# A change to a kernel

A Trainium2 kernel in Tile. Each change is traced through the code before it is run; then its result is given, and at the end why.

## The inputs

From the reference program:

~~~python
D_MODEL = 1024
BATCH = 1
SEQ = 512
DEPTH = 2
CHUNK = 64
HEAD_DIM = 128
EPS = 1e-6
N_HEADS_A = 4
A_WIDTH = N_HEADS_A * HEAD_DIM
IDX_HEADS = 8
IDX_DIM = 64
IDX_TOPK_MAX = 256
N_HEADS_B = 4
GLA_DK = 64
GLA_DV = 128
GLA_GATE_RANK = 16
GLA_TAU = 16.0
B_WIDTH = N_HEADS_B * GLA_DV
N_HEADS_C = 8
C_WIDTH = N_HEADS_C * HEAD_DIM
SB_QBLOCK = 128
ROPE_THETA = 500000.0
ROPE_FRACTION = 4
D_FF = 4 * D_MODEL
N_EVEN = (DEPTH + 1) // 2
N_ODD = DEPTH // 2
AB_SIZES = (
    A_WIDTH, A_WIDTH, A_WIDTH,
    IDX_HEADS * IDX_DIM, IDX_DIM, IDX_HEADS,
    N_HEADS_B * GLA_DK, N_HEADS_B * GLA_DK,
    B_WIDTH,
    GLA_GATE_RANK,
    B_WIDTH,
)
AB_PROJ = sum(AB_SIZES)
kernel_name = "hybrid_dsa_gla_stickbreak_encoder"
_drawn_inputs = setup_inputs
def setup_inputs(seed: int = 0) -> dict:
    key = jax.random.key(seed)
    ks = jax.random.split(key, 16)
    f32 = jnp.float32
    def w(k, shape, fan_in):
        return jax.random.normal(k, shape, f32) * fan_in ** -0.5
    def gain(k, shape):
        return 1.0 + 0.02 * jax.random.normal(k, shape, f32)
    return {
        "x": jax.random.normal(ks[0], (BATCH, SEQ, D_MODEL), f32),
        "g_mix": gain(ks[1], (DEPTH, D_MODEL)),
        "g_ffn": gain(ks[2], (DEPTH, D_MODEL)),
        "w_in_ab": w(ks[3], (N_EVEN, D_MODEL, AB_PROJ), D_MODEL),
        "gq_a": gain(ks[4], (N_EVEN, HEAD_DIM)),
        "gk_a": gain(ks[5], (N_EVEN, HEAD_DIM)),
        "w_gate_up": w(ks[6], (N_EVEN, GLA_GATE_RANK, N_HEADS_B * GLA_DK), GLA_GATE_RANK),
        "b_gate": 0.1 * jax.random.normal(ks[7], (N_EVEN, N_HEADS_B * GLA_DK), f32),
        "g_gla": gain(ks[8], (N_EVEN, GLA_DV)),
        "w_out_ab": w(ks[9], (N_EVEN, A_WIDTH + B_WIDTH, D_MODEL), A_WIDTH + B_WIDTH),
        "w_in_c": w(ks[10], (N_ODD, D_MODEL, 3 * C_WIDTH), D_MODEL),
        "gq_c": gain(ks[11], (N_ODD, HEAD_DIM)),
        "gk_c": gain(ks[12], (N_ODD, HEAD_DIM)),
        "w_out_c": w(ks[13], (N_ODD, C_WIDTH, D_MODEL), C_WIDTH),
        "w_up": w(ks[14], (DEPTH, D_MODEL, D_FF), D_MODEL),
        "w_down": w(ks[15], (DEPTH, D_FF, D_MODEL), D_FF),
    }
def setup_inputs(seed=0):
    import zlib
    import numpy as np
    out = dict(_drawn_inputs(seed))
    spreads = {}
    factors = {'gq_a': 8.0, 'gk_a': 8.0, 'b_gate': 2.892, 'g_gla': 5.989, 'gq_c': 8.0, 'gk_c': 8.0}
    for name, (base, spread) in spreads.items():
        noise = np.random.default_rng([zlib.crc32(name.encode()), seed]).standard_normal(out[name].shape)
        drawn = base * np.exp(spread * noise) if base else spread * noise
        out[name] = __import__('jax').numpy.asarray(drawn.astype(out[name].dtype))
    for name, factor in factors.items():
        out[name] = (out[name] * factor).astype(out[name].dtype)
    return out
~~~

## The kernel

This version passes the check below. Parts that the changes do not touch are left out, as marked.

~~~python
import bisect
import math
from contextlib import ExitStack, contextmanager
import numpy as np
import concourse.bass as bass
import concourse.tile as tile
from concourse import mybir
from concourse._compat import with_exitstack
F = mybir.dt.float32
R = mybir.dt.float32r
U8 = mybir.dt.uint8
AF = mybir.ActivationFunctionType
OP = mybir.AluOpType
AX = mybir.AxisListType
P = 128
D = 1024
S = 512
NT = S // P
KT = D // P
DFF = 4 * D
EPS = 1e-6
NEG = -1.0e30
FMIN = -3.4028234663852886e38
TOPK = 128
HA = 4
IH = 8
ID = 64
HB = 4
DK = 64
HC = 8
TAU = 16.0
CHUNK = 64
THETA = 500000.0
O_QA, O_KA, O_VA, O_IQ, O_IK, O_IW, O_QB, O_KB, O_VB, O_GL, O_OG = (
    0, 512, 1024, 1536, 2048, 2112, 2120, 2376, 2632, 3144, 3160)
ROOM = {"sl": 67, "bank": 8, "raw": 3, "whi": 3, "wlo": 3}
RESERVE = {"sl": 14, "bank": 2}
WINDOW = {"sl": 400, "bank": 200}
EVAC = 0
START = {1: (0,), 2: (2,), 3: (1,), 4: (3,)}
LATER = 500
AHEAD = 100000
WARM = 26
LEVELS = [1, 2, 4, 8, 16, 32, 64, 128, 256]
def plan():
    out = []
    def tm(w, c0):
        for k in range(0, KT, 2):
            out.append(("tm", w, k, c0))
    def fm(w, c0, k0=0, nk=KT):
        out.append(("fm", w, k0, c0, nk))
    def mlp(layer):
        for half in range(2):
            for f in range(16):
                fm(("w_up", layer), (half * 16 + f) * P)
            for d in range(KT):
                for q in range(2):
                    fm(("w_down", layer), d * P, half * 16 + q * 8)
    ab = ("w_in_ab", 0)
    out.append(("misc",))
    fm(ab, O_QB)
    fm(ab, O_QB + P)
    fm(ab, O_KB)
    fm(ab, O_KB + P)
    tm(ab, O_IQ)
    tm(ab, O_VB)
    tm(ab, O_KA)
    for i in range(4):
        fm(ab, O_OG + i * P)
    tm(ab, O_QA)
    tm(ab, O_VA)
    for half in (4, 0):
        for d in range(0, KT, 2):
            out.append(("fm2", ("w_out_ab", 0), half, d * P))
    mlp(0)
    c = ("w_in_c", 0)
    fm(c, 0)
    fm(c, D)
    tm(c, 2 * D)
    for h in range(1, HC):
        if h == 4:
            tm(c, 2 * D + 512)
        fm(c, h * P)
        fm(c, D + h * P)
    for half in (0, 4):
        for d in range(0, KT, 2):
            out.append(("fm2", ("w_out_c", 0), half, d * P))
    mlp(1)
    return out
def const_tables():
    def rope(d, width):
        rot = d // 4
        half = rot // 2
        inv = np.power(np.float32(THETA), -np.arange(half, dtype=np.float32) * np.float32(2.0) / np.float32(rot)).astype(np.float32)
        ang = (np.arange(S, dtype=np.float32)[:, None] * inv[None, :]).astype(np.float32)
        c = np.cos(ang.astype(np.float64)).astype(np.float32)
        s = np.sin(ang.astype(np.float64)).astype(np.float32)
        cc = np.concatenate([c, c], 1).reshape(NT, P, rot).transpose(1, 0, 2).reshape(P, -1)
        ss = np.concatenate([-s, s], 1).reshape(NT, P, rot).transpose(1, 0, 2).reshape(P, -1)
        return cc, ss
# ... lines 101 to 112 left out
class Program:
    LATENCY = 0.14
    TO_TENSOR = 0.27
    FROM_TENSOR = 0.2
    def __init__(self, nc, reserve, window):
        self.nc, self.reserve, self.window = nc, reserve, window
        self.room = {}
        self.ops, self.shift = [], 0
        self.touched, self.users = {}, {}
        self.vector, self.scalar, self.gpsimd, self.tensor, self.sync = (
            Engine(self, e) for e in ("vector", "scalar", "gpsimd", "tensor", "sync"))
    @contextmanager
    def ahead(self, n):
        self.shift += n
        yield
        self.shift -= n
    def add(self, engine, name, call, outs, ins):
        i = len(self.ops)
        deps = set()
        for a, write in [(a, True) for a in outs] + [(a, False) for a in ins]:
            box = self.box(a)
            old = self.touched.setdefault(a.tensor.name, [])
            for other, was_write, j in old:
                if (write or was_write) and j != i and all(o[0] < c[1] and c[0] < o[1] for o, c in zip(other, box)):
                    deps.add(j)
            if write:
                old[:] = [x for x in old if not all(c[0] <= o[0] and o[1] <= c[1] for o, c in zip(x[0], box))]
            old.append((box, write, i))
        tiles = {}
        for a in outs + ins:
            tag = getattr(a.tensor, "tag", None)
            if tag is not None:
                tiles[a.tensor.name] = tag
                self.room[tag] = a.tensor.tag_meta.bufs
        for t in tiles:
            self.users[t] = self.users.get(t, 0) + 1
        frees = engine in ("vector", "scalar") and any(a.space == bass.MemoryType.PSUM for a in ins)
        self.ops.append(dict(engine=engine, call=call, deps=deps, tiles=tiles,
                             prio=i - self.shift - (EVAC if frees else 0),
                             cost=self.cost(engine, name, outs, ins), dma=name == "dma_start" and max(math.prod(a.shape) for a in outs) / 83000))
    @staticmethod
    def box(a):
        pitch, parts = a.ap[0]
        first, column = divmod(a.offset, pitch) if pitch else (0, 0)
        if a.space == bass.MemoryType.PSUM or not pitch:
            return (0, 128), (0, 1 << 30)
        low = column + sum(min(0, st * (n - 1)) for st, n in a.ap[1:])
        high = column + sum(max(0, st * (n - 1)) for st, n in a.ap[1:])
        return (first, first + parts), (low, high + 1)
    def cost(self, engine, name, outs, ins):
        out = outs[0]
        n = max(math.prod(a.shape[1:]) for a in outs + ins)
        if name == "dma_start":
            return 0.45 if engine == "sync" else 1.04
        if engine == "tensor":
            n = math.prod(out.shape[1:])
            if ins[0].dtype == R:
                return max(n / 2400 + 0.0025, 0.107)
            return max(n / 1200, 0.107) if name == "transpose" else max(n / 600, 0.16)
        psum = any(a.space == bass.MemoryType.PSUM for a in ins)
        if engine == "scalar":
            small = sum(1 for a in ins[1:] + outs[1:])
            return 0.00084 * n + (0.05 if psum else 0.09) + 0.093 * small + (4.2 if name == "silu" else 0)
        if engine == "vector":
            fast = not psum and (name in ("memset", "tensor_copy", "tensor_scalar"))
            return 0.065 + n * (0.00052 if fast else 0.00104)
        return 0.1 + n * (0.0009 if name == "memset" else 0.0023)
    def issue(self):
        ops = self.ops
        after = [[] for _ in ops]
        left = [0] * len(ops)
        for i, op in enumerate(ops):
            left[i] = len(op["deps"])
            for d in op["deps"]:
                after[d].append(i)
        est = [0.0] * len(ops)
        engines = ("tensor", "scalar", "vector", "gpsimd", "sync")
        free = {e: 0.0 for e in engines}
        avail = {e: set() for e in engines}
        for i, op in enumerate(ops):
            if not left[i]:
                avail[op["engine"]].add(i)
        places = {tag: [0.0] * n for tag, n in self.room.items()}
        users = dict(self.users)
        placed, tile_end = set(), {}
        dma_free, first, done = 0.0, 0, [False] * len(ops)
        order = []
        def need(i):
            when = est[i]
            want = {}
            for t, tag in ops[i]["tiles"].items():
                if t not in placed:
                    want[tag] = want.get(tag, 0) + 1
# ... lines 206 to 212 left out
        for _ in ops:
            best = None
            for e in engines:
# ... lines 216 to 222 left out
                best = (t, e, i)
            if best is None:
                raise RuntimeError(f"no instruction can be issued; first left: {first} {ops[first]}, places {places}")
            t, e, i = best
            op = ops[i]
            avail[e].remove(i)
            done[i] = True
            order.append(i)
            free[e] = end = t + op["cost"]
            op["at"] = t
            if op["dma"]:
                dma_free = max(dma_free, end + 1.4) + op["dma"]
                end = dma_free + 0.6
            for tile_, tag in op["tiles"].items():
                if tile_ not in placed:
                    placed.add(tile_)
                    places[tag].pop(0)
                tile_end[tile_] = max(tile_end.get(tile_, 0.0), end)
                users[tile_] -= 1
                if not users[tile_]:
                    bisect.insort(places[tag], tile_end[tile_] + self.TO_TENSOR)
            for j in after[i]:
                to = ops[j]["engine"]
                lat = (self.LATENCY if e != "tensor" != to else
                       self.TO_TENSOR if e != "tensor" else self.FROM_TENSOR if to != "tensor" else 0.0)
                est[j] = max(est[j], end + lat)
                left[j] -= 1
                if not left[j]:
                    avail[ops[j]["engine"]].add(j)
            while first < len(ops) and done[first]:
                first += 1
        self.makespan = max(free.values())
        for i in order:
            ops[i]["ins"] = ops[i]["call"]()
class Engine:
    def __init__(self, program, name):
        self.program, self.name = program, name
    def __getattr__(self, what):
        fn = getattr(getattr(self.program.nc, self.name), what)
        def record(*args, **kw):
            aps = [a for a in args if hasattr(a, "tensor")]
            outs, ins = aps[:1], aps[1:]
            for k, a in kw.items():
                if hasattr(a, "tensor"):
                    (outs if k == "accum_out" else ins).append(a)
            self.program.add(self.name, what, lambda: fn(*args, **kw), outs, ins)
        return record
@with_exitstack
def body(ctx: ExitStack, tc, xT, wch, wgu, small, table, masks, out, tap=None):
    PSUM = bass.MemoryType.PSUM
    prog = Program(tc.nc, RESERVE, WINDOW)
    V, A, G, T, Y = prog.vector, prog.scalar, prog.gpsimd, prog.tensor, prog.sync
    const = ctx.enter_context(tc.tile_pool(name="const", bufs=1))
    wpool = ctx.enter_context(tc.tile_pool(name="wpool", bufs=3))
    slots = ctx.enter_context(tc.tile_pool(name="slots", bufs=1))
    tiny = ctx.enter_context(tc.tile_pool(name="tiny", bufs=1))
    psum = ctx.enter_context(tc.tile_pool(name="psum", bufs=1, space=PSUM))
    def sl(dt=F, shape=(P, S)):
        return slots.tile(list(shape), dt, name="sl", tag="sl", bufs=ROOM["sl"])
    def acc_bank(shape=(P, S)):
        return psum.tile(list(shape), F, name="bank", tag="bank", bufs=ROOM["bank"])
    def ps_bank(shape=(P, S)):
        return psum.tile(list(shape), F, name="bank", tag="bank", bufs=ROOM["bank"])
    def tn(w, name, bufs=2):
        return tiny.tile([P, w], F, name=name, tag=name, bufs=bufs)
    tc.nc.scalar.preload_act_table_set("natural_log_exp_and_others")
    tbl = const.tile([P, table.shape[1]], F, name="tbl")
    mkf = slots.tile([P, masks.shape[1]], F, name="sl", tag="sl", bufs=ROOM["sl"])
    mk = const.tile([P, masks.shape[1]], U8, name="mk")
    sm = const.tile([P, small.shape[1]], F, name="sm")
    wg = const.tile([80, 2 * P], F, name="wg")
    h = [const.tile([P, S], F, name=f"h{k}") for k in range(KT)]
    with prog.ahead(AHEAD):
        Y.dma_start(sm, small)
    G.dma_start(tbl, table)
# ... lines 298 to 306 left out
    rc = const.tile([P, 3, P], R, name="rc")
    V.tensor_copy(rc, tbl[:, 0:3 * P].rearrange("p (a b) -> p a b", a=3))
    identR, triR, chunkR = rc[:, 0], rc[:, 1], rc[:, 2]
    ones = const.tile([P, P], F, name="ones")
    eps1 = const.tile([P, 1], F, name="eps1")
# ... lines 312 to 315 left out
    b_gate, g_gla = sm[:, 32:34], sm[:, 34:35]
    gq_c, gk_c = sm[:, 35:36], sm[:, 36:37]
    gq_col, gk_col = sm[:, 37:38], sm[:, 38:39]
    gq_a, gk_a = sm[:, 39:71], sm[:, 71:103]
    def split(src, hi, lo, scale=None):
        if scale is None:
            A.activation(hi, src, AF.Copy)
            V.tensor_tensor(lo, src, hi.bitcast(F), OP.subtract)
        else:
            A.activation(hi, src, AF.Copy, scale=scale)
            V.scalar_tensor_tensor(lo, src, scale, hi.bitcast(F), OP.mult, OP.subtract)
    order = plan()
    ready = {}
    state = {"next": 0, "got": 0}
    def load(i):
        raw = wpool.tile([P, 1024], F, name="raw", tag="raw", bufs=ROOM["raw"])
        hi = wpool.tile([P, 1024], R, name="whi", tag="whi", bufs=ROOM["whi"])
        lo = wpool.tile([P, 1024], R, name="wlo", tag="wlo", bufs=ROOM["wlo"])
        ready[i] = (hi, lo)
        if i < 2:
            return [(raw[:, c:c + 512], wch[i][:, c:c + 512], hi[:, c:c + 512], lo[:, c:c + 512]) for c in (0, 512)]
        with prog.ahead(AHEAD):
            Y.dma_start(raw, wch[i])
        with prog.ahead(AHEAD if i > 2 else 0):
            split(raw, hi, lo)
    def weights():
        i = state["got"]
        state["got"] += 1
        while state["next"] <= min(i + 2, len(order) - 1):
            load(state["next"])
            state["next"] += 1
        return ready.pop(i)
    def mm3(dst, lh, rh, first, last):
        (lhi, llo), (rhi, rlo) = lh, rh
        T.matmul(dst, lhi, rhi, start=first, stop=False, skip_group_check=True)
        T.matmul(dst, lhi, rlo, start=False, stop=False, skip_group_check=True)
        T.matmul(dst, llo, rhi, start=False, stop=last, skip_group_check=True)
    def proj_fm(act, dst, first=True, last=True):
        hi, lo = weights()
        for k in range(8):
            c = slice(k * P, k * P + P)
            mm3(dst, (hi[:, c], lo[:, c]), (act[k][0], act[k][1]), first and k == 0, last and k == 7)
    def proj_fm2(act, dsts):
        hi, lo = weights()
        for j, dst in enumerate(dsts):
            for k in range(4):
                c = slice((j * 4 + k) * P, (j * 4 + k) * P + P)
                mm3(dst, (hi[:, c], lo[:, c]), act[k], k == 0, k == 3)
    def proj_tm(n, tts):
        banks = {t: acc_bank() for t in tts}
        for kk in range(0, KT, 2):
            hi, lo = weights()
            for k in range(2):
                c = slice(k * S, k * S + S)
                nh, nl = n[kk + k]
                for t in tts:
                    ts = slice(t * P, t * P + P)
                    mm3(banks[t], (nh[:, ts], nl[:, ts]), (hi[:, c], lo[:, c]),
                        kk + k == 0, kk + k == KT - 1)
        return banks
    def norm_in(k, gain, n):
        nh, nl = sl(R), sl(R)
        split(h[k], nh, nl, gain[:, k:k + 1])
        n[k] = (nh, nl)
    def sum_squares(ks, acc, engine):
        for k in ks:
            if k == 0:
                A.activation(acc, h[k], AF.Square)
            else:
                sq = sl()
                A.activation(sq, h[k], AF.Square)
                engine.tensor_tensor(acc, acc, sq, OP.add)
    def rsqrt(v, w, mk_tile):
        y, t = mk_tile(), mk_tile()
        A.activation(y[:, :w], v, AF.Ln)
        A.activation(y[:, :w], y[:, :w], AF.Exp, scale=-0.5)
        A.activation(t[:, :w], y[:, :w], AF.Square)
        V.scalar_tensor_tensor(t[:, :w], v, -0.5, t[:, :w], OP.mult, OP.mult)
        V.scalar_tensor_tensor(y[:, :w], t[:, :w], 1.5, y[:, :w], OP.add, OP.mult)
        return y
    def column_sums(x):
        xh, xl = sl(R), sl(R)
        split(x, xh, xl)
        pb = ps_bank()
        T.matmul(pb, onesR, xh, start=True, stop=False)
        T.matmul(pb, onesR, xl, start=False, stop=True)
        return pb
    def mean_fm(acc):
        pb = column_sums(acc)
        v = sl()
        V.tensor_scalar(v, pb, 1.0 / D, EPS, OP.mult, OP.add)
        return v
    def mean_tm(acc):
        pb = ps_bank()
        for t in range(NT):
            T.matmul(pb[:, t:t + 1], acc[:, t * P:t * P + P], ones[:, 0:1], start=True, stop=True,
                     skip_group_check=True)
        v = tn(NT, "vt")
        V.tensor_scalar(v, pb[:, :NT], 1.0 / D, EPS, OP.mult, OP.add)
        return v
    def mlp(n, acc, nxt):
        v = mean_fm(acc)
        r2, t = sl(), sl()
        A.activation(r2, v, AF.Ln)
        A.activation(r2, r2, AF.Exp, scale=-1.0)
        V.scalar_tensor_tensor(t, v, -1.0, r2, OP.mult, OP.mult)
        V.scalar_tensor_tensor(r2, t, 2.0, r2, OP.add, OP.mult)
        for half in range(2):
            act = []
            for f in range(16):
                dst = acc_bank()
                proj_fm(n, dst)
                a = sl()
                ah, al = sl(R), sl(R)
                A.activation(a, dst, AF.Relu)
                V.tensor_tensor(a, a, a, OP.mult)
                split(a, ah, al)
                act.append((ah, al))
            for d in range(KT):
                dst = acc_bank()
                proj_fm(act[:8], dst, True, False)
                proj_fm(act[8:], dst, False, True)
                a = sl()
                V.tensor_tensor(a, dst, r2, OP.mult)
                V.tensor_tensor(h[d], h[d], a, OP.add)
                if half == 1:
                    nxt(d)
    def transpose4(dst, srcs):
        for i, s in enumerate(srcs):
            T.transpose(dst[:, i * P:i * P + P], s, ident)
    def weighted(dst, v, pT):
        for i in range(NT):
            mm3(dst[:, i * P:], v[i], pT[i], i == 0, i == NT - 1)
    def turn(p):
        res = []
        for i in range(NT):
            pt = ps_bank()
            for j in range(i, NT):
                T.transpose(pt[:, (j - i) * P:(j - i + 1) * P], p[j][:, i * P:i * P + P], ident)
            w = (NT - i) * P
            ph, pl = sl(R), sl(R)
            split(pt[:, :w], ph[:, :w], pl[:, :w])
            res.append((ph[:, :w], pl[:, :w]))
        return res
    V.memset(ones, 1.0)
    onesR = const.tile([P, P], R, name="ones_r")
    V.tensor_copy(onesR, ones)
    bank = ps_bank()
    for _ in range(WARM):
        T.matmul(bank[:, 0:P], onesR, onesR, start=True, stop=True, skip_group_check=True)
    n = {}
    acc = sl()
    parts = [load(0), load(1)]
    state["next"] = 2
    for k in range(KT):
        for i in START.get(k, ()):
            raw, src, hi, lo = parts[i // 2][i % 2]
            with prog.ahead(AHEAD):
                Y.dma_start(raw, src)
            split(raw, hi, lo)
        with prog.ahead(AHEAD):
            Y.dma_start(h[k], xT[:, k])
# ... lines 478 to 484 left out
    rF = rsqrt(vf, S, sl)
    bank = acc_bank()
# ... lines 487 to 492 left out
    A.activation(mi, pt.rearrange("p (t c) -> p t c", t=NT), AF.Copy)
    def rope(x4, cos, sin, t1):
        V.tensor_tensor(t1, x4[:, :, ::-1, :], sin, OP.mult)
        V.tensor_tensor(x4, x4, cos, OP.mult)
        V.tensor_tensor(x4, x4, t1, OP.add)
    def tabI(tb, t):
        return tb[:, t].rearrange("p (two c) -> p two c", two=2)[:, None].to_broadcast([P, IH, 2, 8])
    qb, kb = [], []
    for dst, sc_ in ((qb, DK ** -0.5), (kb, 1.0)):
# ... lines 502 to 514 left out
        A.activation(g2, g2, AF.Exp, scale=-1.0)
        A.activation(g2, g2, AF.Ln, bias=1.0)
# ... lines 517 to 522 left out
    rt = tiny.tile([P, NT, 2, 8], F, name="rt_ik")
# ... lines 524 to 537 left out
        A.activation(iqs[t], iq_ps[t], AF.Copy, scale=rT[:, t:t + 1])
    sc = {}
    for t in (1, 2, 3):
        nk = (t + 1) * P
        q4 = iqs[t].rearrange("p (h c) -> p h c", h=IH)
        rt = tiny.tile([P, IH, 2, 8], F, name="rt_iq", bufs=2)
# ... lines 544 to 667 left out
    def qk_heads(gain, gain_col):
        ct, st = (sl()[:, 0:P].rearrange("p (t c) -> p t c", t=NT) for _ in range(2))
        V.tensor_tensor(ct, cosA, gain[:, None, :].to_broadcast([P, NT, 32]), OP.mult)
        V.tensor_tensor(st.rearrange("p t (two c) -> p t two c", two=2), sinA.rearrange("p t (two c) -> p t two c", two=2),
                        gain.rearrange("p (two c) -> p two c", two=2)[:, None, ::-1, :].to_broadcast([P, NT, 2, 16]),
                        OP.mult)
        banks = proj_tm(n, range(NT))
        ssq = tn(NT * HA, "ssq")
        for t in range(NT):
            sq = sl()
            for hh in range(HA):
                c = slice(hh * P, hh * P + P)
                A.activation(sq[:, c], banks[t][:, c], AF.Square, accum_out=ssq[:, t * HA + hh:t * HA + hh + 1])
        v = tn(NT * HA, "vqk")
        V.scalar_tensor_tensor(v.rearrange("p (t h) -> p t h", t=NT), ssq.rearrange("p (t h) -> p t h", t=NT), 1.0 / P,
                               evT[:, :, None].to_broadcast([P, NT, HA]), OP.mult, OP.add)
        rho = rsqrt(v, NT * HA, lambda: tn(NT * HA, "rho", 4))
        res = {}
        for t in range(NT):
            x = sl()
            for hh in range(HA):
                c = slice(hh * P, hh * P + P)
                A.activation(x[:, c], banks[t][:, c], AF.Copy, scale=rho[:, t * HA + hh:t * HA + hh + 1])
            x4 = x.rearrange("p (h c) -> p h c", h=HA)[:, :, 0:32].rearrange("p h (two c) -> p h two c", two=2)
            tab = lambda tb: tb[:, t].rearrange("p (two c) -> p two c", two=2)[:, None].to_broadcast([P, HA, 2, 16])
            r1 = tiny.tile([P, HA, 2, 16], F, name="rt_a", bufs=2)
            rope(x4, tab(ct), tab(st), r1)
            res[t] = x
        fmh = []
        for hh in range(HA):
            pt = ps_bank()
            transpose4(pt, [res[t][:, hh * P:hh * P + P] for t in range(NT)])
            xh, xl = sl(R), sl(R)
            split(pt, xh, xl, gain_col)
            fmh.append((xh, xl))
        return fmh
    kT = qk_heads(gk_a, gk_col)
    og = const.tile([P, HB, S], F, name="og")
    for i in range(HB):
        bank = acc_bank()
        proj_fm(n, bank)
        V.tensor_tensor(og[:, i], bank, rF, OP.mult)
    def silu():
        ins = tc.nc.scalar.activation(og, og, AF.Silu)
        tc.nc.scalar.preload_act_table_set("natural_log_exp_and_others")
        return ins
    prog.add("scalar", "silu", silu, [og], [og])
    oT = {}
    for p in range(2):
        ad = []
        for t in range(2):
            ah, al = sl(R), sl(R)
            split(att[p][t], ah, al)
            ad.append((ah, al))
        for hh in range(2):
            head = 2 * p + hh
            bank = acc_bank()
            segs = []
            for i in range(NT):
                c = slice((i % 2) * 256 + hh * P, (i % 2) * 256 + hh * P + P)
                segs.append((i, i * P, P, (ad[i // 2][0][:, c], ad[i // 2][1][:, c])))
            x128, x256 = off128[p, hh], off256[p, hh]
            segs.append((0, P, P, (x128[0][:, 0:P], x128[1][:, 0:P])))
            segs.append((2, 3 * P, P, (x128[0][:, P:2 * P], x128[1][:, P:2 * P])))
            segs.append((0, 2 * P, 2 * P, (x256[0][:, 0:256], x256[1][:, 0:256])))
            segs.append((1, 2 * P, 2 * P, (x256[0][:, 256:512], x256[1][:, 256:512])))
            segs.sort(key=lambda z: z[0])
            c = slice(head * P, head * P + P)
            for si, (i, t0, w, a2) in enumerate(segs):
                mm3(bank[:, t0:t0 + w], (vb[i][0][:, c], vb[i][1][:, c]), a2, si == 0, si == len(segs) - 1)
            os_, sq = sl(), sl()
            A.activation(os_, bank, AF.Copy)
            A.activation(sq, bank, AF.Square)
            pb = column_sums(sq)
            A.activation(sq, pb, AF.Ln, scale=1.0 / P, bias=eps1)
            A.activation(sq, sq, AF.Exp, scale=-0.5)
            V.scalar_tensor_tensor(os_, os_, g_gla, sq, OP.mult, OP.mult)
            V.tensor_tensor(os_, os_, og[:, head], OP.mult)
            oh, ol = sl(R), sl(R)
            split(os_, oh, ol)
            oT[HA + head] = (oh, ol)
    qT = qk_heads(gq_a, gq_col)
    va_ps = proj_tm(n, range(NT))
    va = {}
    for t in range(NT):
        vh, vl = sl(R), sl(R)
        split(va_ps[t], vh, vl, rT[:, t:t + 1])
        va[t] = (vh, vl)
    scale = P ** -0.5
    for hh in range(HA):
        pr = {}
        for t in range(NT):
            nk = (t + 1) * P
            ts = slice(t * P, t * P + P)
            z = ps_bank()
            zz = z[:, :nk]
            mm3(zz, (qT[hh][0][:, ts], qT[hh][1][:, ts]), (kT[hh][0][:, :nk], kT[hh][1][:, :nk]), True, False)
            T.matmul(zz, identR, sel[t], start=False, stop=True, skip_group_check=True)
            mx, den = tn(1, "mx", 4), tn(1, "den", 4)
            V.tensor_reduce(mx, zz, AX.X, OP.max)
            V.tensor_scalar(mx, mx, -scale, None, OP.mult)
            e = sl()
            A.activation(e[:, :nk], zz, AF.Exp, scale=scale, bias=mx, accum_out=den)
            V.reciprocal(den, den)
            V.tensor_scalar(e[:, :nk], e[:, :nk], den, None, OP.mult)
            pr[t] = e
        pT = turn(pr)
        bank = acc_bank()
        c = slice(hh * P, hh * P + P)
        weighted(bank, {i: (va[i][0][:, c], va[i][1][:, c]) for i in range(NT)}, pT)
        oh, ol = sl(R), sl(R)
        split(bank, oh, ol)
        oT[hh] = (oh, ol)
    def out_proj(oT, halves, gain):
        n, acc = {}, sl()
        for hi_, half in enumerate(halves):
            for d in range(0, KT, 2):
                banks = [acc_bank(), acc_bank()]
                proj_fm2([oT[half + k] for k in range(4)], banks)
                for j in range(2):
                    V.tensor_tensor(h[d + j], h[d + j], banks[j], OP.add)
                    if hi_ == 1:
                        norm_in(d + j, gain, n)
                        sum_squares([d + j], acc, G)
        return n, acc
    n2, acc2 = out_proj(oT, (4, 0), g_ffn[0])
    n1, acc1 = {}, sl()
    def into_layer1(d):
        norm_in(d, g_mix[1], n1)
        sum_squares([d], acc1, G)
    mlp(n2, acc2, into_layer1)
    n = n1
    vt = mean_tm(acc1)
    rT = rsqrt(vt, NT, lambda: tn(NT, "rt", 4))
    evF = mean_fm(acc1)
    V.tensor_scalar(evF, evF, EPS, None, OP.mult)
    def qk_c(gain, extra):
        bank = acc_bank()
        proj_fm(n, bank)
        x, sq = sl(), sl()
        A.activation(x, bank, AF.Copy, scale=extra)
        A.activation(sq, bank, AF.Square)
        pb = column_sums(sq)
        v = sl()
        V.scalar_tensor_tensor(v, pb, 1.0 / P, evF, OP.mult, OP.add)
        rho = rsqrt(v, S, sl)
        V.scalar_tensor_tensor(x, x, gain, rho, OP.mult, OP.mult)
        xh, xl = sl(R), sl(R)
        split(x, xh, xl)
        return xh, xl
    oT = {}
    v = {}
    def v_c(grp):
        banks = proj_tm(n, range(NT))
        for t in range(NT):
            vh, vl = sl(R), sl(R)
            split(banks[t], vh, vl, rT[:, t:t + 1])
            v[grp, t] = (vh, vl)
    def stick(hh, q, k):
# ... lines 827 to 845 left out
        bank = acc_bank()
        c = slice((hh % 4) * P, (hh % 4 + 1) * P)
        weighted(bank, {i: (v[hh // 4, i][0][:, c], v[hh // 4, i][1][:, c]) for i in range(NT)}, pT)
        oh, ol = sl(R), sl(R)
        split(bank, oh, ol)
        oT[hh] = (oh, ol)
    for hh in range(HC):
# ... lines 853 to 861 left out
    ctx.enter_context(tc.manual_schedule())
    prog.issue()
    if tap is not None:
        tap(prog)
def lay_out(inputs):
    f = {k: np.asarray(v) for k, v in inputs.items()}
    blocks = []
    wab = f["w_in_ab"][0]
    misc = np.concatenate([wab[:, O_IK:O_IK + ID], wab[:, O_GL:O_GL + 16], wab[:, O_IW:O_IW + IH],
                           np.zeros((D, 40), np.float32)], 1)
    for item in plan():
        if item == ("misc",):
            item = ("fm", None, 0, 0, KT)
        w = misc if item[1] is None else f[item[1][0]][item[1][1]]
        if item[0] == "tm":
            _, _, k, c0 = item
            b = w[k * P:(k + 2) * P, c0:c0 + 512].reshape(2, P, 512).transpose(1, 0, 2)
        elif item[0] == "fm":
            _, _, k0, c0, nk = item
            b = w[k0 * P:(k0 + nk) * P, c0:c0 + P].reshape(nk, P, P).transpose(1, 0, 2)
        else:
            _, _, k0, c0 = item
            b = w[k0 * P:(k0 + 4) * P, c0:c0 + 2 * P].reshape(4, P, 2, P).transpose(1, 2, 0, 3)
        blocks.append(b.reshape(P, 1024))
    col = lambda v: v.reshape(-1, P).T
    rest = lambda v: col(np.concatenate([np.ones(32, np.float32), v[32:]]))
    small = np.concatenate(
        [col(f["g_mix"][0]), col(f["g_mix"][1]), col(f["g_ffn"][0]), col(f["g_ffn"][1]), col(f["b_gate"][0]),
         col(f["g_gla"][0]), col(f["gq_c"][0]), col(f["gk_c"][0]),
         rest(f["gq_a"][0]), rest(f["gk_a"][0]),
         np.broadcast_to(f["gq_a"][0][:32], (P, 32)), np.broadcast_to(f["gk_a"][0][:32], (P, 32))], 1)
    table, masks = const_tables()
    arrays = {
        "xT": f["x"][0].T.reshape(KT, P, S).transpose(1, 0, 2),
        "wch": np.stack(blocks),
        "wgu": f["w_gate_up"][0],
        "small": small,
        "table": table,
        "masks": masks,
    }
    return {k: np.ascontiguousarray(v) for k, v in arrays.items()}
def kernel(**inputs):
    import concourse.bacc as bacc
    from concourse.bass_utils import run_bass_kernel_spmd
    arrays = lay_out(inputs)
    nc = bacc.Bacc("TRN2", target_bir_lowering=False, num_devices=1)
    aps = {k: nc.dram_tensor(k, a.shape, mybir.dt.from_np(a.dtype), kind="ExternalInput").ap()
           for k, a in arrays.items()}
    res = nc.dram_tensor("out_0_dram", (P, KT, S), F, kind="ExternalOutput").ap()
    with tile.TileContext(nc) as tc:
        body(tc, aps["xT"], aps["wch"], aps["wgu"], aps["small"], aps["table"], aps["masks"], res)
    r = run_bass_kernel_spmd(nc, [arrays], core_ids=[0])
    got = r.results[0]["out_0_dram"]
    return np.ascontiguousarray(got.transpose(2, 1, 0).reshape(1, S, D))
~~~

## The check

Each version is built for the chip and then run in the instruction-level simulator with its race detector on. The run must end, and the outputs must be finite and agree with the reference within bounds. A version can fail by a data race, a semaphore race, a deadlock, NaN or inf, wrong values, a read of memory that it has not written, or a refusal by the build. The simulator fills memory that was never written with NaN and refuses most reads of bytes that still belong to an earlier tile. Tile gives a tile its slot at its first write; tiles of one tag take their slots in the order in which the code first writes them, while other ready work may be reordered; a deadlock over slots is found when the kernel is built. The race detector takes semaphore waits and drains, with what follows from them, as order. Queue order serves between TensorE's matmuls and transposes, except in the row-tile case below; on another engine it does not order a compute instruction's write after an earlier compute instruction's read, whatever the distance. It also counts as data races, when nothing orders them, two engines on one PSUM bank and 32-partition quadrant, reads included; two matmuls from different row tiles of one tiling mode into one bank and quadrant; and two Pool instructions in which different Q7 cores both read or both write the same 16 partitions, the cores being counted from each operand's start partition. A wait on an engine's compute instruction covers its earlier compute instructions. Most reads of SBUF or PSUM bytes last written under another tensor's name are refused, padding included.

## Change 1, to the kernel above

~~~diff
--- before.py
+++ after.py
@@ -33,15 +33,24 @@
 THETA = 500000.0
 O_QA, O_KA, O_VA, O_IQ, O_IK, O_IW, O_QB, O_KB, O_VB, O_GL, O_OG = (
     0, 512, 1024, 1536, 2048, 2112, 2120, 2376, 2632, 3144, 3160)
-ROOM = {"sl": 67, "bank": 8, "raw": 3, "whi": 3, "wlo": 3}
-RESERVE = {"sl": 14, "bank": 2}
+ROOM = {"sl": 66, "bank": 8, "raw": 3, "ws": 4, "wh": 8, "wl": 8, "hf": 6}
+RESERVE = {"sl": 8, "bank": 2}
 WINDOW = {"sl": 400, "bank": 200}
+SLAB = 8
 EVAC = 0
 START = {1: (0,), 2: (2,), 3: (1,), 4: (3,)}
 LATER = 500
 AHEAD = 100000
 WARM = 26
 LEVELS = [1, 2, 4, 8, 16, 32, 64, 128, 256]
+def mlp_order():
+    out = [("up", 0, i) for i in range(SLAB // 2)]
+    for s in range(DFF // P // SLAB):
+        for i in range(KT):
+            if i % 2 == 0 and (s + 1) * SLAB * P < DFF:
+                out.append(("up", s + 1, i // 2))
+            out.append(("down", s, i))
+    return out
 def plan():
     out = []
     def tm(w, c0):
@@ -50,12 +59,12 @@
     def fm(w, c0, k0=0, nk=KT):
         out.append(("fm", w, k0, c0, nk))
     def mlp(layer):
-        for half in range(2):
-            for f in range(16):
-                fm(("w_up", layer), (half * 16 + f) * P)
-            for d in range(KT):
-                for q in range(2):
-                    fm(("w_down", layer), d * P, half * 16 + q * 8)
+        for kind, s, i in mlp_order():
+            if kind == "up":
+                for j in range(2):
+                    fm(("w_up", layer), (s * SLAB + 2 * i + j) * P)
+            else:
+                fm(("w_down", layer), i * P, s * SLAB, SLAB)
     ab = ("w_in_ab", 0)
     out.append(("misc",))
     fm(ab, O_QB)
@@ -167,7 +176,7 @@
         if engine == "tensor":
             n = math.prod(out.shape[1:])
             if ins[0].dtype == R:
-                return max(n / 2400 + 0.0025, 0.107)
+                return max(n * 0.0004285 + 0.0073, 0.109)
             return max(n / 1200, 0.107) if name == "transpose" else max(n / 600, 0.16)
         psum = any(a.space == bass.MemoryType.PSUM for a in ins)
         if engine == "scalar":
@@ -254,6 +263,12 @@
         self.makespan = max(free.values())
         for i in order:
             ops[i]["ins"] = ops[i]["call"]()
+class Halves:
+    def __init__(self, tiles):
+        self.tiles = tiles
+    def __getitem__(self, idx):
+        c = idx[1]
+        return self.tiles[c.start // 512][:, c.start % 512:(c.stop - 1) % 512 + 1]
 class Engine:
     def __init__(self, program, name):
         self.program, self.name = program, name
@@ -325,19 +340,46 @@
             A.activation(hi, src, AF.Copy, scale=scale)
             V.scalar_tensor_tensor(lo, src, scale, hi.bitcast(F), OP.mult, OP.subtract)
     order = plan()
-    ready = {}
+    strassen = {}
+    for i, item in enumerate(order):
+        if item[0] == "fm" and item[1][0] == "w_up":
+            strassen[i] = (item[3] // P) % 2
+    ready, raws = {}, {}
     state = {"next": 0, "got": 0}
+    def wtile(dt, tag):
+        return wpool.tile([P, 512], dt, name=tag, tag=tag, bufs=ROOM[tag])
     def load(i):
         raw = wpool.tile([P, 1024], F, name="raw", tag="raw", bufs=ROOM["raw"])
-        hi = wpool.tile([P, 1024], R, name="whi", tag="whi", bufs=ROOM["whi"])
-        lo = wpool.tile([P, 1024], R, name="wlo", tag="wlo", bufs=ROOM["wlo"])
-        ready[i] = (hi, lo)
+        if i in strassen:
+            with prog.ahead(AHEAD):
+                Y.dma_start(raw, wch[i])
+                if strassen[i] == 0:
+                    raws[i] = raw
+                else:
+                    ready[i] = combine(raws.pop(i - 1), raw)
+            return
+        parts = [(wtile(R, "wh"), wtile(R, "wl")) for _ in range(2)]
+        ready[i] = Halves([p[0] for p in parts]), Halves([p[1] for p in parts])
         if i < 2:
-            return [(raw[:, c:c + 512], wch[i][:, c:c + 512], hi[:, c:c + 512], lo[:, c:c + 512]) for c in (0, 512)]
+            return [(raw[:, c * 512:c * 512 + 512], wch[i][:, c * 512:c * 512 + 512], parts[c][0], parts[c][1])
+                    for c in range(2)]
         with prog.ahead(AHEAD):
             Y.dma_start(raw, wch[i])
         with prog.ahead(AHEAD if i > 2 else 0):
-            split(raw, hi, lo)
+            for c in range(2):
+                split(raw[:, c * 512:c * 512 + 512], *parts[c])
+    def combine(ra, rb):
+        a11, a12, a21, a22 = ra[:, 0:512], ra[:, 512:1024], rb[:, 0:512], rb[:, 512:1024]
+        s1, s2, s3, s4 = (wtile(F, "ws") for _ in range(4))
+        V.tensor_tensor(s1, a21, a22, OP.add)
+        V.tensor_tensor(s2, s1, a11, OP.subtract)
+        V.tensor_tensor(s3, a11, a21, OP.subtract)
+        V.tensor_tensor(s4, a12, s2, OP.subtract)
+        res = {}
+        for name, src in (("a11", a11), ("s2", s2), ("s1", s1), ("a12", a12), ("s3", s3), ("a22", a22), ("s4", s4)):
+            res[name] = wtile(R, "wh"), wtile(R, "wl")
+            split(src, *res[name])
+        return res
     def weights():
         i = state["got"]
         state["got"] += 1
@@ -345,6 +387,9 @@
             load(state["next"])
             state["next"] += 1
         return ready.pop(i)
+    def pair_weights():
+        state["got"] += 1
+        return weights()
     def mm3(dst, lh, rh, first, last):
         (lhi, llo), (rhi, rlo) = lh, rh
         T.matmul(dst, lhi, rhi, start=first, stop=False, skip_group_check=True)
@@ -413,6 +458,66 @@
         v = tn(NT, "vt")
         V.tensor_scalar(v, pb[:, :NT], 1.0 / D, EPS, OP.mult, OP.add)
         return v
+    HALF = S // 2
+    def half_tile():
+        return slots.tile([P, HALF], F, name="hf", tag="hf", bufs=ROOM["hf"])
+    def mix_in(i, gain, n):
+        xa, xb, t12, t34 = sl(), sl(), sl(), sl()
+        A.activation(xa, h[2 * i], AF.Copy, scale=gain[:, 2 * i:2 * i + 1])
+        A.activation(xb, h[2 * i + 1], AF.Copy, scale=gain[:, 2 * i + 1:2 * i + 2])
+        n[i] = moving(i, xa, xb, t12, t34, n)
+    def moving(i, xa, xb, t12, t34, store):
+        lo_, hi_ = slice(0, HALF), slice(HALF, S)
+        V.tensor_tensor(t12[:, lo_], xa[:, hi_], xa[:, lo_], OP.subtract)
+        V.tensor_tensor(t12[:, hi_], xb[:, hi_], t12[:, lo_], OP.subtract)
+        V.tensor_tensor(t34[:, lo_], xb[:, hi_], xa[:, hi_], OP.subtract)
+        V.tensor_tensor(t34[:, hi_], xb[:, lo_], t12[:, hi_], OP.subtract)
+        if i % 2 == 0:
+            store["b11"] = sl(R), sl(R)
+        c = lo_ if i % 2 == 0 else hi_
+        b11 = tuple(x[:, c] for x in store["b11"])
+        split(xa[:, lo_], *b11)
+        res = {"b11": b11}
+        for names, src in ((("b21", "b22"), xb), (("t1", "t2"), t12), (("t3", "t4"), t34)):
+            both = sl(R), sl(R)
+            split(src, *both)
+            for name, c in zip(names, (lo_, hi_)):
+                res[name] = tuple(x[:, c] for x in both)
+        return res
+    def up_pair(n):
+        w = pair_weights()
+        r1, r2_, r3, r4 = (acc_bank() for _ in range(4))
+        p1, p6, p5, p4 = (x[:, 0:HALF] for x in (r1, r2_, r3, r4))
+        def product(dst, wname, xname, first, last):
+            for k in range(KT // 2):
+                c = slice(k * P, k * P + P)
+                mm3(dst, (w[wname][0][:, c], w[wname][1][:, c]), n[k][xname], first and k == 0, last and k == KT // 2 - 1)
+        ya, yb = sl(), sl()
+        s1, u2, u3 = half_tile(), half_tile(), half_tile()
+        lo_, hi_ = slice(0, HALF), slice(HALF, S)
+        product(p1, "a11", "b11", True, False)
+        A.activation(s1, p1, AF.Copy)
+        product(p6, "s2", "t2", True, False)
+        V.tensor_tensor(u2, p6, s1, OP.add)
+        product(p5, "s1", "t1", True, False)
+        product(p1, "a12", "b21", False, True)
+        A.activation(ya[:, lo_], p1, AF.Relu)
+        product(p6, "s3", "t3", False, True)
+        V.tensor_tensor(u3, p6, s1, OP.add)
+        V.tensor_tensor(yb[:, hi_], p5, u3, OP.add)
+        product(p4, "a22", "t4", True, True)
+        V.tensor_tensor(yb[:, lo_], p4, u3, OP.add)
+        product(p5, "s4", "b22", False, True)
+        V.tensor_tensor(ya[:, hi_], p5, u2, OP.add)
+        A.activation(yb, yb, AF.Relu)
+        A.activation(ya[:, hi_], ya[:, hi_], AF.Relu)
+        res = []
+        for y in (ya, yb):
+            A.activation(y, y, AF.Square)
+            both = sl(R), sl(R)
+            split(y, *both)
+            res.append(both)
+        return res
     def mlp(n, acc, nxt):
         v = mean_fm(acc)
         r2, t = sl(), sl()
@@ -420,26 +525,18 @@
         A.activation(r2, r2, AF.Exp, scale=-1.0)
         V.scalar_tensor_tensor(t, v, -1.0, r2, OP.mult, OP.mult)
         V.scalar_tensor_tensor(r2, t, 2.0, r2, OP.add, OP.mult)
-        for half in range(2):
-            act = []
-            for f in range(16):
-                dst = acc_bank()
-                proj_fm(n, dst)
-                a = sl()
-                ah, al = sl(R), sl(R)
-                A.activation(a, dst, AF.Relu)
-                V.tensor_tensor(a, a, a, OP.mult)
-                split(a, ah, al)
-                act.append((ah, al))
-            for d in range(KT):
-                dst = acc_bank()
-                proj_fm(act[:8], dst, True, False)
-                proj_fm(act[8:], dst, False, True)
-                a = sl()
-                V.tensor_tensor(a, dst, r2, OP.mult)
-                V.tensor_tensor(h[d], h[d], a, OP.add)
-                if half == 1:
-                    nxt(d)
+        act = {}
+        for kind, s, i in mlp_order():
+            if kind == "up":
+                act.setdefault(s, []).extend(up_pair(n))
+                continue
+            dst = acc_bank()
+            proj_fm(act[s], dst)
+            a = sl()
+            V.tensor_tensor(a, dst, r2, OP.mult)
+            V.tensor_tensor(h[i], h[i], a, OP.add)
+            if (s + 1) * SLAB * P == DFF:
+                nxt(i)
     def transpose4(dst, srcs):
         for i, s in enumerate(srcs):
             T.transpose(dst[:, i * P:i * P + P], s, ident)
@@ -787,8 +884,9 @@
                 for j in range(2):
                     V.tensor_tensor(h[d + j], h[d + j], banks[j], OP.add)
                     if hi_ == 1:
-                        norm_in(d + j, gain, n)
                         sum_squares([d + j], acc, G)
+                if hi_ == 1:
+                    mix_in(d // 2, gain, n)
         return n, acc
     n2, acc2 = out_proj(oT, (4, 0), g_ffn[0])
     n1, acc1 = {}, sl()
@@ -877,8 +975,10 @@
             _, _, k, c0 = item
             b = w[k * P:(k + 2) * P, c0:c0 + 512].reshape(2, P, 512).transpose(1, 0, 2)
         elif item[0] == "fm":
-            _, _, k0, c0, nk = item
+            _, name, k0, c0, nk = item
             b = w[k0 * P:(k0 + nk) * P, c0:c0 + P].reshape(nk, P, P).transpose(1, 0, 2)
+            if name is not None and name[0] == "w_up":
+                b = b.reshape(P, nk // 2, 2, P).transpose(0, 2, 1, 3)
         else:
             _, _, k0, c0 = item
             b = w[k0 * P:(k0 + 4) * P, c0:c0 + 2 * P].reshape(4, P, 2, P).transpose(1, 2, 0, 3)
@@ -904,7 +1004,7 @@
     import concourse.bacc as bacc
     from concourse.bass_utils import run_bass_kernel_spmd
     arrays = lay_out(inputs)
-    nc = bacc.Bacc("TRN2", target_bir_lowering=False, num_devices=1)
+    nc = bacc.Bacc("TRN2", target_bir_lowering=False, num_devices=1, dynamic_dma_scratch_size=2048)
     aps = {k: nc.dram_tensor(k, a.shape, mybir.dt.from_np(a.dtype), kind="ExternalInput").ap()
            for k, a in arrays.items()}
     res = nc.dram_tensor("out_0_dram", (P, KT, S), F, kind="ExternalOutput").ap()
~~~

### Trace

1. The hunks in order.
- Constants: `ROOM` drops `whi`/`wlo`, adds `ws` 4, `wh` 8, `wl` 8, `hf` 6, and takes `sl` from 67 to 66. `RESERVE["sl"]` goes from 14 to 8. `SLAB` and `mlp_order` are new.
- `plan`: the MLP weights are reordered.
- `cost`: matmul timing only, so it affects issue order.
- `Halves`: indexes two 512-column tiles as one 1024-column one.
- `load`/`combine`: tags `raw`, `ws`, `wh`, `wl`, and seven weight combinations.
- `pair_weights`: advances `got` by two.
- `mix_in`, `moving`, `up_pair`: `sl` and `hf` tiles, four PSUM banks.
- `mlp`: slab order.
- `out_proj`: `mix_in` per pair of k.
- `lay_out`: even k before odd k for `w_up`.
- `kernel`: `dynamic_dma_scratch_size=2048`.

2. Does weight consumption match `plan`? `mlp_order` emits up(0,0..3). Then, for s=0, it emits up(1,0), down(0,0), down(0,1), up(1,1) and so on; for s=3, 4·8·128 = 4096 is not below `DFF`, so only downs appear. `plan` and `mlp` both walk this list. One up is two blocks, and `strassen[i]` is j. `pair_weights` skips the first block and pops the second, where `ready[i] = combine(raws.pop(i - 1), raw)` stored the result. The lookahead `min(i + 2, ...)` covers the following pair. The indices agree.

3. Does `Halves` return the right columns? For `slice(512, 1024)` it picks tile 1 and columns 0 to (1023 % 512)+1 = 512. For `slice(896, 1024)` it picks tile 1 and 384:512. For 384:512 it picks tile 0 and 384:512. The printed users never cross 512.

4. Does the algebra give W_up·x? `lay_out` puts even k in columns 0:512 and odd k in 512:1024, so `a11` is first m block with even k and `a12` the same m with odd k. `mix_in(i)` takes h[2i] and h[2i+1], which matches column block i. The moving operands are T1 = B12−B11, T2 = B22−T1, T3 = B22−B12 and t4 = B21−T2. C11 = P1+P2 comes from bank p1. C12 = U2+P5+P3 comes from `ya[:, hi_]`. C21 = U3+P4, with the sign carried inside t4. C22 = U3+P5 is read before S4·B22 is added to p5. These are Winograd's formulas.

5. Does the mid-group read of p1, p6 and p5 break accumulation? The Trainium skill's PSUM page says a synchronised read of a partial sum in the middle of a group is allowed, and that VectorE and ScalarE accesses do not change the bits. The second product on each bank has `first` False, so no `start` clears them. `box` treats a PSUM tile as whole, so `deps` orders the read against the later matmul. No two groups share a bank.

6. Are all bytes written before they are read? `b11` is allocated at even i; its low half is written by i=0 and its high half by i=1, and each product names only its own half. `xa` is split only in `lo_`, but its whole tile is written by the activation. `ya` and `yb` have both halves written before the whole-tile `Square`. `u2`, `u3` and `s1` are full [P,256] tiles. All are written under their own names.

7. Are the operands legal? The moving width is 256 within one bank. Each `V.tensor_tensor` reading PSUM has one PSUM input and one SBUF input, as in `V.tensor_tensor(u2, p6, s1, OP.add)`. No Pool instruction touches PSUM. These are legal.

8. Can the weight tags lock? A pair takes 7 of 8 `wh` slots. The next pair's `a11` may take the eighth, and the products free `a11`, `s2`, `s1`, … in the order split. Any blocked split waits on slots that earlier products release without it. The placement rule sits in `need`, which is partly left out, so no fault is established there.

9. Does SBUF hold it? The change in bytes per partition: `sl` −2048; `hf` 6·256·4 = +6144; weights before 9·4096 = 36864, after `raw` 12288 + `ws` 8192 + `wh` 16384 + `wl` 16384 = 53248, so +16384. The net is +20480. The scratch shrinks from 16 KiB to 2048, which gives back 14336. A further 6144 bytes must come from slack, so the total is due.

10. Large tags after the change: `sl` 66·2048 = 135168, `hf` 6144, weights 53248, sum 194560. Constants: `h` 16384; `og` 4·512·4 = 8192; `tbl` at least 384 columns for `rc` plus 256 for the 32-column rope tables and 128 for the 16-column ones, 768·4 = 3072; `sm` 103·4 = 412; `wg` 1024; `rc` 1536; `ones` 512; `ones_r` 512; `eps1` 4. That is 31648, and the running sum is 226208.

11. The printed `tiny` tags: `rt_a` 2·512 = 1024, `rt_iq` 2·512 = 1024, `rt_ik` 256, `ssq` 128, `vqk` 128, `rho` 256, `vt` 32, `rt` 64, `mx` 16, `den` 16, sum 2944. The lower bound is 229152, without `mk` and anything in the omitted lines. The Trainium skill's SBUF page gives 224 KiB active = 229376. Less the 2048 scratch, 227328 remain. The bound is over by at least 1824 bytes.

12. Does the same count admit the earlier version? There it gives 229152 − 20480 = 208672 against about 208 KiB, leaving about 4320 for `mk` and the rest. That is consistent with the earlier version building, and 4320 is below the 6144 required. All pools enter `ctx` and live to the end, so `const`, `wpool`, `slots` and `tiny` stand together; no printed line lets them overlap.

13. Weighing: the arithmetic, PSUM reads and indices hold on the printed lines. The slot question in step 8 is open but unsupported. The space excess is independent of schedule and is met while pools are placed, before any simulation. The forecast is a refusal by the build for lack of SBUF, with remaining doubt over how exactly the builder counts its limit.

Verdict before the run: the build refuses it (chance of passing: 24 in 100).

### Result

The version was refused by the build.

~~~text
ValueError: Not enough space for pool "tiny" with 3.375 kb per partition, max_allocated=0 in MemoryType.SB. There was 0.46875 kb per partition left
  Pool allocated at kernel.py:293
  line 1012, in kernel: body(tc, aps["xT"], aps["wch"], aps["wgu"], aps["small"], aps["table"], aps["masks"], res)
~~~

## Trying a fix

Steps 9 to 12 found this: `tiny` asks for 3.375 kb (3456 bytes) with 0.46875 kb (480) left, so 2976 are missing. Two fewer `hf` slots return 2048, one fewer buffer of `rt_a` and `rt_iq` 512 each: 3072, without touching the tighter `sl` count.

~~~diff
--- before.py
+++ after.py
@@ -34,5 +34,5 @@
 O_QA, O_KA, O_VA, O_IQ, O_IK, O_IW, O_QB, O_KB, O_VB, O_GL, O_OG = (
     0, 512, 1024, 1536, 2048, 2112, 2120, 2376, 2632, 3144, 3160)
-ROOM = {"sl": 66, "bank": 8, "raw": 3, "ws": 4, "wh": 8, "wl": 8, "hf": 6}
+ROOM = {"sl": 66, "bank": 8, "raw": 3, "ws": 4, "wh": 8, "wl": 8, "hf": 4}
 RESERVE = {"sl": 8, "bank": 2}
 WINDOW = {"sl": 400, "bank": 200}
@@ -638,5 +638,5 @@
         nk = (t + 1) * P
         q4 = iqs[t].rearrange("p (h c) -> p h c", h=IH)
-        rt = tiny.tile([P, IH, 2, 8], F, name="rt_iq", bufs=2)
+        rt = tiny.tile([P, IH, 2, 8], F, name="rt_iq", bufs=1)
         rope(q4[:, :, 0:16].rearrange("p h (two c) -> p h two c", two=2), tabI(cosI, t), tabI(sinI, t), rt)
         qT = []
@@ -788,5 +788,5 @@
             x4 = x.rearrange("p (h c) -> p h c", h=HA)[:, :, 0:32].rearrange("p h (two c) -> p h two c", two=2)
             tab = lambda tb: tb[:, t].rearrange("p (two c) -> p two c", two=2)[:, None].to_broadcast([P, HA, 2, 16])
-            r1 = tiny.tile([P, HA, 2, 16], F, name="rt_a", bufs=2)
+            r1 = tiny.tile([P, HA, 2, 16], F, name="rt_a", bufs=1)
             rope(x4, tab(ct), tab(st), r1)
             res[t] = x
~~~

`tiny` falls to 2432 bytes with 2528 left, a margin of 96. One pair needs `s1`, `u2` and `u3`, so four `hf` slots leave one for the next pair; each rope temporary is held only until its add. The remaining risk is a lock over `hf`, `sl` or the weight tags, which the refusal hid, or a fault from the 2048-byte scratch. Passing is somewhat more likely than not. Chance of passing: 62 in 100.

The patched version was refused by the build.

~~~text
RuntimeError: no instruction can be issued; first left: 2616 {'engine': 'vector', 'call': <function Engine.__getattr__.<locals>.record.<locals>.<lambda> at 0x7f7190d0c7c0>, 'deps': {2565, 2615}, 'tiles': {'hf_961': 'hf_slots_62', 'bank_954': 'bank_psum_68', 'hf_959': 'hf_slots_62'}, 'prio': 2616, 'cost': 0.33124, 'dma': False}, places {'sm_const_56': [], 'tbl_const_56': [], 'sl_slots_62': [273.321498232939, 273.918978232939, 274.9035062329387, 276.49557023293943, 276.72226223293944, 276.9063782329391, 277.17564623293947, 277.4023382329395, 277.8557222329395, 278.0824142329395, 278.10133823293916, 278.53579823293956, 278.76249023293957, 281.3739782329392, 281.81621823293915, 282.74493823293915, 283.2314182329392, 283.34241823293917, 283.9398982329392, 286.61301823293917, 286.6150582329392, 288.7366982329392, 289.3341782329392, 289.93165823293924, 290.52913823293926, 290.52913823293926, 291.09277423293844, 296.47410623293797, 302.44890623293816, 309.27800695582977, 310.4729669558298], 'mk_const_56': [113.13894623293126], 'wg_const_56': [39.387870232931725], 'rc_const_56': [], 'eps1_con
~~~

### A second try, on top of the first

The space refusal is gone, but four `hf` slots were too few, and a lock now shows. Instruction 2616 reads `bank_954` and `hf_959` and writes `hf_961`: it is `V.tensor_tensor(u3, p6, s1, OP.add)`. All earlier instructions are issued. Its pair holds `s1` and `u2`; likely later pairs, issued ahead, hold the other two slots, and each needs its own `u3` before it can release `s1`. The printed dictionary is cut before its `hf` entry. A repair can end this holding while waiting without asking for the bytes again. The halves of `ya` and `yb` stand empty meanwhile: `s1` fits `yb[:, hi_]`, `u2` fits `ya[:, hi_]`, `u3` fits `yb[:, lo_]`. So `hf` goes, and two `sl` slots with a matching reserve take its space.

~~~diff
--- before.py
+++ after.py
@@ -34,6 +34,6 @@
 O_QA, O_KA, O_VA, O_IQ, O_IK, O_IW, O_QB, O_KB, O_VB, O_GL, O_OG = (
     0, 512, 1024, 1536, 2048, 2112, 2120, 2376, 2632, 3144, 3160)
-ROOM = {"sl": 66, "bank": 8, "raw": 3, "ws": 4, "wh": 8, "wl": 8, "hf": 4}
-RESERVE = {"sl": 8, "bank": 2}
+ROOM = {"sl": 68, "bank": 8, "raw": 3, "ws": 4, "wh": 8, "wl": 8}
+RESERVE = {"sl": 10, "bank": 2}
 WINDOW = {"sl": 400, "bank": 200}
 SLAB = 8
@@ -460,6 +460,4 @@
         return v
     HALF = S // 2
-    def half_tile():
-        return slots.tile([P, HALF], F, name="hf", tag="hf", bufs=ROOM["hf"])
     def mix_in(i, gain, n):
         xa, xb, t12, t34 = sl(), sl(), sl(), sl()
@@ -494,6 +492,6 @@
                 mm3(dst, (w[wname][0][:, c], w[wname][1][:, c]), n[k][xname], first and k == 0, last and k == KT // 2 - 1)
         ya, yb = sl(), sl()
-        s1, u2, u3 = half_tile(), half_tile(), half_tile()
         lo_, hi_ = slice(0, HALF), slice(HALF, S)
+        s1, u2, u3 = yb[:, hi_], ya[:, hi_], yb[:, lo_]
         product(p1, "a11", "b11", True, False)
         A.activation(s1, p1, AF.Copy)
~~~

`u3` now writes a tile its pair already holds, so that wait cannot recur. Each reuse overwrites a half only after, or in the same instruction as, its last read: `yb[:, hi_]` after `u3` has taken `s1`, `yb[:, lo_]` after both sums. Dropping `hf` frees 4096 bytes, two `sl` slots take them, and `tiny` keeps its 96 spare. `ya` and `yb` are held earlier; a lock over `sl`, banks or weight tags may still show. Passing is likelier than not. Chance of passing: 66 in 100.

The patched version passed the check.

The last run confirms that the repair builds and agrees with the reference in the simulator; it was not run on a chip. The two patches together cure both faults. The second try's "`yb[:, lo_]` after both sums" is inexact: the second sum, `V.tensor_tensor(yb[:, lo_], p4, u3, OP.add)`, overwrites that half in the instruction that reads it last. That later pairs held the other `hf` slots stays inferred. How `RESERVE` and `WINDOW` hold an instruction back lies in left-out lines of `issue`, so that 68 `sl` slots with a reserve of 10 suffice rests on the run alone. Given up are the `hf` tag, a later taking of the slots of `ya` and `yb`, which are now held from `u2` and `s1` on, and one buffer each of `rt_iq` and `rt_a`. The larger `sl` count and reserve were not tested alone.

## Why change 1 failed

A pool must fit in what the pools before it leave per partition. The change grows the pools by 20480 and the smaller scratch returns 14336, so 6144 had to come from slack. Counting the limit as 224 KiB less the scratch, from the 16 KiB and 224 KiB of the Trainium skill's SBUF page, the earlier kernel's spare was 6144 − 2976 = 3168 bytes. Before the change, the smaller weight tags and the absence of `hf` kept the pools inside the limit.

The first try's four slots broke a second rule: where a pair keeps one slot of a tag while it waits for another of the same tag, enough slots must remain for one pair to finish, in the order in which the instructions of the pairs are issued. No run shows this lock with six.

On a chip. The build refuses this version, so no program exists and nothing reaches a chip.

The trace in hindsight. The forecast of the trace was right, by the right cause. Step 11 decided it, with steps 9, 10 and 12. Step 11's "at least 1824 bytes" was a lower bound; the message gives 2976. The other 1152 divide into 512 in "tiny" (3456 against 2944) and 640 outside it, from what the bound left out (`mk`, whose width is not printed, and any padding, wider `tbl` or tiles in omitted lines) and perhaps from how exactly the builder counts its limit. Step 12's 4320 was likewise a ceiling on the earlier slack; the figure is 3168.

Step 8 left the slot question open for the weight tags; the patched version keeps the `wh` and `wl` counts and passed, which settles that doubt for it. The step did not ask the same of `hf`, where the first try, by cutting the count to four, met a lock.

To carry over. When a change grows a pool or adds tags, add up every pool in bytes per partition, long-lived constants included, and compare the growth, less any space given back elsewhere, with the slack of the earlier version. Before taking slots from a tag to win space, check what each user holds while it waits for the next slot.
